# A change to a kernel

A Trainium2 kernel in raw Bass for eight cores. Each change is traced through the code before it is run; then its result is given, and at the end why.

## The inputs

From the reference program:

~~~python
D_MODEL = 1024
BATCH = 1
SEQ = 1024
DEPTH = 2
DEC_BATCH = 8
DEC_SEQ = 4
PAST_LEN = 4096
PAGE_SIZE = 128
D_CONV_A = D_MODEL // 2
D_CONV_B = D_MODEL // 2
CONV_A_WIDTH = 31
CONV_B_WIDTH = 3
N_HEADS = 8
Q_LORA = 384
KV_LORA = 256
QK_NOPE = 128
QK_ROPE = 64
V_DIM = 128
ROPE_THETA = 10000.0
SM_SCALE = (QK_NOPE + QK_ROPE) ** -0.5
Q_BLOCK = 128
D_FF = -(-8 * D_MODEL // (3 * 256)) * 256
N_CONV_LAYERS = (DEPTH + 1) // 2
N_MLA_LAYERS = DEPTH // 2
RMS_EPS = 1e-6
LN_EPS = 1e-5
kernel_name = "hybrid_conformer_shortconv_mla_decoder_step"
~~~

The reference program's inputs, by name, type and shape, before any split over the cores:

~~~text
x_prompt: float32 [1, 1024, 1024]
x_sample: float32 [8, 4, 1024]
state_conv_a: float32 [1, 8, 30, 512]
state_conv_b: float32 [1, 8, 2, 512]
cache_kv_latent: float32 [1, 320, 128, 256]
cache_k_rope: float32 [1, 320, 128, 64]
page_table: int32 [8, 32]
mix_pre_gain: float32 [2, 1024]
mix_post_gain: float32 [2, 1024]
ffn_pre_gain: float32 [2, 1024]
ffn_post_gain: float32 [2, 1024]
w_ffn_gate: float32 [2, 1024, 2816]
w_ffn_up: float32 [2, 1024, 2816]
w_ffn_down: float32 [2, 2816, 1024]
w_in_conv: float32 [1, 1024, 2560]
conv_a_w: float32 [1, 31, 512]
conv_a_b: float32 [1, 512]
ln_a_gain: float32 [1, 512]
ln_a_bias: float32 [1, 512]
conv_b_w: float32 [1, 3, 512]
w_out_conv: float32 [1, 1024, 1024]
w_in_mla: float32 [1, 1024, 704]
q_norm_gain: float32 [1, 384]
w_uq: float32 [1, 384, 1536]
kv_norm_gain: float32 [1, 256]
w_uk: float32 [1, 256, 8, 128]
w_uv: float32 [1, 256, 8, 128]
w_o_mla: float32 [1, 1024, 1024]
~~~

## The kernel

This version passes the check below. Parts that the changes do not touch are left out, as marked.

~~~python
from contextlib import ExitStack
import numpy as np
import concourse.bass as bass
from concourse import mybir
F32 = mybir.dt.float32
F32R = mybir.dt.float32r
I32 = mybir.dt.int32
U32 = mybir.dt.uint32
ALU = mybir.AluOpType
ACT = mybir.ActivationFunctionType
AX_X = mybir.AxisListType.X
CORES = 8
# ... lines 13 to 21 left out
GROUPS = 3
# ... lines 23 to 25 left out
DC = D // P
D_FF = 2816
FC = D_FF // P
# ... lines 29 to 758 left out
def out_stage(nc, c, t):
# ... lines 760 to 762 left out
    G0, G1, G2 = range(GROUPS)
    tiles = [(m, g) for m in range(EARLY) for g in range(GROUPS)] + [(m, g) for g in (G0, G1) for m in LATE] + [(m, G2) for m in LAST]
    FFN = DC
    with ExitStack() as ctx:
# ... lines 767 to 778 left out
        norm = Norm(nc, ctx, c, "out0", [(G0, "post", c.acc, DC, ROW_MIX_POST, c.acc), (G0, "pre", c.y, DC, ROW_FFN_PRE, c.acc),
                                         (G1, "post", c.acc, DC, ROW_MIX_POST, c.acc)],
# ... lines 781 to 896 left out
FFN_PAIRS = FC // 2
FIRST_UNIT, LAST_UNIT = 2, FC - 1
# ... lines 899 to 925 left out
                return [(raw[:], w_key[:, :, at:at + P])]
            return [(raw[:, :, i * ROPE:(i + 1) * ROPE], w_key[:, :, at:at + ROPE]) for i in range(2)]
        what, f = FFN_SEQ[n]
        if what == "down":
            return [(raw[:].rearrange("p k n -> p (k n)"), t["w_ffn_down"][layer][f * P:(f + 1) * P, :])]
        return [(raw[:], view[what][:, :, f * P:(f + 1) * P])]
    return views
class OwnQueries:
    PIECES = GROUPS + 1
    def __init__(self, nc, norm, c, own, stream, first, bank, space):
        sem = lambda n: nc.alloc_semaphore(f"own_{n}")
        self.norm, self.c, self.own, self.stream, self.first = norm, c, own, stream, first
        columns = lambda x: x.rearrange("p (k n) -> p k n", n=OWN_TOKENS)
        self.y = columns(space[:, 0:DC * OWN_TOKENS])
        self.bank = columns(bank[:, 0:QC * OWN_TOKENS])
        at, places = (LC + 1) * TOKENS, []
        for chunks in (QC, DC, 1):
            places.append(columns(c.acc[:].rearrange("p k n -> p (k n)")[:, at:at + chunks * OWN_TOKENS]))
            at += chunks * OWN_TOKENS
        own.acc, own.y_kept, self.rstd = places
        self.picked, self.done, self.root_picked = sem("tokens_picked"), sem("queries_done"), sem("inverse_roots_picked")
    def columns(self, g):
        cols = self.c.groups[g]
        stop = min(cols.stop, SEQ)
        pieces = [(slice(cols.start // CORES, stop // CORES), slice(OWN_FIRST - cols.start % CORES, stop - cols.start, CORES))]
        return pieces + [(slice(OWN, OWN_TOKENS), slice(SEQ - cols.start, TOKENS - cols.start))] * (cols.stop > SEQ)
    def pick(self, act, g):
        for own_columns, columns in self.columns(g):
            act.copy(self.y[:, :, own_columns], self.c.y[:, :, self.c.groups[g]][:, :, columns]).then_inc(self.picked, 1)
    def pick_root(self, dve, rstd, g):
        dve.wait_ge(self.norm.residual_dve, GROUPS)
        for own_columns, columns in self.columns(g):
            dve.tensor_copy(self.rstd[:, 0, own_columns], rstd[:, columns]).then_inc(self.root_picked, 1)
    def pick_residual(self, act):
        act.wait_ge(self.norm.residual_dve, GROUPS)
        act.wait_ge(self.picked, self.PIECES)
        act.copy(self.own.y_kept, self.y)
    def pe(self, pe):
        pe.wait_ge(self.picked, self.PIECES)
        for j in range(QC):
            n = self.first + j
            self.stream.wait_folded(pe, n)
            for k in range(DC):
                mm = pe.matmul(self.bank[:, j, :], self.c.raw[n % RAW][:, k, :], self.y[:, k, :], start=(k == 0), stop=(k == DC - 1))
        mm.then_inc(self.done, 1)
    def dve(self, dve):
        dve.wait_ge(self.done, 1)
        dve.wait_ge(self.root_picked, self.PIECES)
        dve.tensor_tensor(self.own.acc, self.bank, self.rstd.to_broadcast([P, QC, OWN_TOKENS]), ALU.mult)
HALF = DC // 2
LOW_K, HIGH_K = slice(0, HALF), slice(HALF, DC)
PARTS = ("A21", "A22", "S1", "A11", "S2", "A12", "S3", "S4")
PARTS_AT_START = ("A11", "A12", "A21", "A22", "S2", "S1", "S3", "S4")
SUM_PARTS = ("S2", "S1", "S3", "S4")
WEIGHT_SUMS = ("S1", "S3", "S2", "S4")
TOKEN_SUMS, TOKEN_SPLITS = ("T3", "T1", "T2", "T4"), ("T3", "T2", "T1", "T4")
UNIT = ("P1", "P6", "P5", "P7", "G2U", "P4", "G2G", "P2", "P3")
UNIT_AT_START = ("G2U", "G2G", "P1", "P6", "P5", "P7", "P4", "P2", "P3")
UNIT_AT_END = ("P1", "P6", "P5", "P7", "G2U", "P4", "P3", "P2", "G2G")
USED_BY = {"S2": "P6", "S1": "P5", "S3": "P7", "S4": "P3"}
USERS = {"A11": ("P1", "G2G"), "A21": ("G2U",), "A22": ("G2U", "P4"), "A12": ("G2G", "P2")}
JOINED, JOINED_AT_END = ("U2", "U3", "W", "C22", "C21", "C11", "C12"), ("U2", "U3", "W", "C22", "C21", "C12", "C11")
def part_order(f):
    return PARTS_AT_START if f == FIRST_UNIT else PARTS
def joined_order(f):
    return JOINED_AT_END if f == LAST_UNIT else JOINED
def unit_order(f):
    return UNIT_AT_END if f == LAST_UNIT else UNIT_AT_START if f == FIRST_UNIT else UNIT
def ffn_stage(nc, c, own, t):
    G = GROUPS
    G0, G1, LATE_GROUP = range(G)
    order = [(f, g) for g in range(G) for f in (0, 1)]
    at = {x: n for n, x in enumerate(order)}
    FIRST = len(order)
    def before(f, g):
        return at[f - 1, g] + 1
    def count(groups, f, g):
        return at[f, g] + 1 if f < FIRST_UNIT else FIRST + G * (f - FIRST_UNIT) + groups(f).index(g) + 1
    def silu_groups(f):
        return (G1, G0, LATE_GROUP) if f == LAST_UNIT else (LATE_GROUP, G0, G1)
    hidden_groups = silu_groups
    def split_groups(f):
        return hidden_groups(f) if f % 2 else (G0, G1, LATE_GROUP)
    down_tiles = [(q, m, g) for q in range(FFN_PAIRS - 1) for m in range(DC) for g in range(G)]
    down_tiles += [(FFN_PAIRS - 1, m, g) for g in range(G) for m in range(DC)]
    down_at = {x: n for n, x in enumerate(down_tiles)}
    LAST_DOWN = (FFN_PAIRS - 1) * DC * G
    with ExitStack() as ctx:
        sb = lambda n, s, d=F32: ctx.enter_context(nc.sbuf_tensor(n, s, d))
        sem = lambda n: nc.alloc_semaphore(n)
        ps = lambda n: ctx.enter_context(nc.psum_tensor(n, [P, 512], F32))
        hi_slots, lo_slots = c.w_hi, c.w_lo
        c.w_hi, c.w_lo = hi_slots + [sb("w_down_hi", [P, DC, P], F32R)], lo_slots + [sb("w_down_lo", [P, DC, P], F32R)]
        hidden = sb("hidden", [P, max(TOKENS, DC * OWN_TOKENS)])
        hid_hi, hid_lo = sb("hidden_hi", [P, 2, TOKENS], F32R), sb("hidden_lo", [P, 2, TOKENS], F32R)
        HALF_PAIR = HALF * PAIR
        squares_at = -(-nc.sbuf_base // 32) * 32
        squares = sb("ffn_squares", [P, max(DC * GW, 2 * HALF_PAIR + PAIR)])
        space = (squares[:, 0:DC * GW], sb("ffn_rstd", [P, GW])[:])
        gate_bank, up_bank, down_bank = [ps(f"gate_bank{g}") for g in range(G)], [ps(f"up_bank{g}") for g in range(G)], [ps(f"down_bank{j}") for j in range(2)]
        bank_a, bank_b, bank_c, side = gate_bank[G0], up_bank[G0], gate_bank[G1], up_bank[G1]
        gate_done, up_done, silu_done, hidden_set = sem("gate_done"), sem("up_done"), sem("silu_done"), sem("hidden_set")
        gate_scaled, silu_scaled = sem("gate_scaled"), sem("silu_scaled")
        hid_hi_set, hid_lo_set, down_done, down_added = sem("hidden_hi_set"), sem("hidden_lo_set"), sem("down_done"), sem("down_added")
        key_done, key_taken = sem("keys_done"), sem("keys_taken")
        part_hi, part_lo, weights_summed = sem("part_hi_set"), sem("part_lo_set"), sem("weights_summed")
        tokens_summed, sum_hi, sum_lo = sem("tokens_summed"), sem("token_sum_hi_set"), sem("token_sum_lo_set")
        unit_done, first_kept, joined = sem("unit_product_done"), sem("first_product_kept"), sem("products_joined")
        y_spilled, y_back = sem("residual_spilled"), [sem(f"residual_back{g}") for g in range(G)]
        normed, again_hi, again_lo = sem("late_group_normed"), sem("late_hi_again"), sem("late_lo_again")
        norm = Norm(nc, ctx, c, "ffn0", [(1, "pre", c.y, DC, ROW_FFN_PRE, c.acc), (2, "post", c.acc, DC, ROW_MIX_POST, c.acc),
                                         (2, "late", c.y, DC, ROW_FFN_PRE, c.y)], space, down_bank[0], folds=2)
        def summed(eng, g):
            eng.wait_ge(down_added, down_at[FFN_PAIRS - 1, DC - 1, g] + 1)
        units = [(g, "post", c.acc, DC, ROW_FFN_POST, c.acc) for g in range(G)] + [(g, "late", c.y, DC, None, c.y) for g in range(G)]
        LATE = G
        SUM_BEHIND = (4, 7, KEY_BLOCKS * G - 1)
        key_norm = Norm(nc, ctx, c, "key0", units, space, gate_bank[0], summed)
        def released(n):
            if whole_block(n):
                return stream.lo_set, stream.whole_count(n)
            what, f = FFN_SEQ[n]
            return part_lo, part_count(f, "S4" if what == "gate" else "S3")
        stream = Stream(nc, c, "ffn", ffn_views(t, 0), ffn_slot, first=2, gains=ffn_gains, whole=whole_block, released=released)
        BLOCKS = len(FFN_SEQ) + KEY_BLOCKS
        queries = OwnQueries(nc, key_norm, c, own, stream, BLOCKS, down_bank[0], hidden)
        block = ctx.enter_context(nc.Block())
        last_banks = down_bank + [bank_c, bank_b, side, up_bank[LATE_GROUP], gate_bank[LATE_GROUP]]
        key_banks = gate_bank[1:] + up_bank + down_bank[1:]
        key_tiles = [(b, g) for g in range(G) for b in range(KEY_BLOCKS)]
        block_at = {x: n for n, x in enumerate(FFN_SEQ)}
        three = down_bank + [side]
        def bank_of_down(n):
            return last_banks[(n - LAST_DOWN) % len(last_banks)] if n >= LAST_DOWN else three[n % len(three)]
        def slot_free(n):
            if n >= len(FFN_SEQ):
                return (((unit_done, unit_count(LAST_UNIT, UNIT_AT_END[-1])),) * 2 + ((down_done, len(down_tiles)),))[n - len(FFN_SEQ)]
            what, f = FFN_SEQ[n]
            if what == "down":
                if f < 2:
                    return (gate_done, up_done)[f], at[1, G - 1] + 1
                return down_done, f // 2 * DC * G
            return ()
        def unit_count(f, what):
            return len(UNIT) * (f - FIRST_UNIT) + unit_order(f).index(what) + 1
        def part_count(f, part):
            return len(PARTS) * (f - FIRST_UNIT) + part_order(f).index(part) + 1
        def weight_sum_count(f, part):
            return len(WEIGHT_SUMS) * (f - FIRST_UNIT) + WEIGHT_SUMS.index(part) + 1
        def joined_count(f, what):
            return len(JOINED) * (f - FIRST_UNIT) + joined_order(f).index(what) + 1
        def token_sum_count(what):
            return TOKEN_SUMS.index(what) + 1
        def token_split_count(what):
            return TOKEN_SPLITS.index(what) + 1
        def over(name, chunks, columns, offset):
            return nc.alloc_sbuf_tensor_at(name, [P, chunks, columns], F32R, offset=offset)[:]
        PART, QUARTER = 4 * HALF * P, 4 * HALF_PAIR
        spots = [over(f"weight_sum{j}", HALF, P, c.y_at + j * PART) for j in range(6)]
        sum_ring = [(spots[2 * j], spots[2 * j + 1]) for j in range(3)]
        at_y = c.y_at + 6 * PART
        quarters = [over(f"token_sum{j}", HALF, PAIR, at_y + j * QUARTER) for j in range(3)]
        short = over("token_sum_lo_first", HALF - 1, PAIR, at_y + 3 * QUARTER)
        in_squares = [over(f"token_sum{3 + j}", HALF, PAIR, squares_at + j * QUARTER) for j in range(2)]
        lone = over("token_sum_lo_last", 1, PAIR, squares_at + 2 * QUARTER)
        pair0, pair1 = c.groups[G0], c.groups[G1]
        whole = slice(0, HALF)
# ... lines 1093 to 1111 left out
        def _(sp):
# ... lines 1113 to 1115 left out
            for g in range(G):
# ... lines 1117 to 1120 left out
        def _(pe):
# ... lines 1122 to 1130 left out
            def down(n):
                q, m, g = down_tiles[n]
# ... lines 1133 to 1135 left out
                if n >= LAST_DOWN:
                    if n - LAST_DOWN >= len(last_banks):
                        pe.wait_ge(down_added, n - len(last_banks) + 1)
                    else:
                        pe.wait_ge(down_added, LAST_DOWN)
                        pe.wait_ge(hidden_set, count(hidden_groups, LAST_UNIT, (G0, G0, G1, G0, G1, LATE_GROUP, LATE_GROUP)[n - LAST_DOWN]))
                else:
                    if n >= len(three):
                        pe.wait_ge(down_added, n - len(three) + 1)
                    if three[n % len(three)] is side:
                        pe.wait_ge(joined, joined_count(2 * q + 2, "C12"))
# ... lines 1147 to 1163 left out
            def unit(f):
# ... lines 1165 to 1167 left out
                for what in unit_order(f):
                    if what == "P1":
                        if f == FIRST_UNIT:
                            pe.wait_ge(silu_done, count(silu_groups, f - 1, G0))
                        else:
                            pe.wait_ge(joined, joined_count(f - 1, "C11"))
                        mm = product(f, "A11", operand(LOW_K, G0), a)
                    elif what == "P2":
                        pe.wait_ge(first_kept, f - FIRST_UNIT + 1)
                        mm = product(f, "A12", operand(HIGH_K, G0), a)
                    elif what == "P6":
                        if f == FIRST_UNIT:
                            pe.wait_ge(sum_lo, token_split_count("T2"))
                        pe.wait_ge(hidden_set, count(hidden_groups, f - 1, G0))
# ... lines 1182 to 1187 left out
                    elif what == "P5":
                        if f == FIRST_UNIT:
                            pe.wait_ge(silu_done, count(silu_groups, f - 1, G1))
                            pe.wait_ge(sum_lo, token_split_count("T1"))
                        else:
                            pe.wait_ge(hidden_set, count(hidden_groups, f - 1, G1))
                        mm = product(f, "S1", token_sum("T1"), cc)
                    elif what == "P7":
                        if f == FIRST_UNIT:
                            pe.wait_ge(hidden_set, count(hidden_groups, f - 1, G1))
                            pe.wait_ge(sum_lo, token_split_count("T3"))
                        elif f % 2:
                            pe.wait_ge(down_added, f // 2 * DC * G)
                        else:
                            pe.wait_ge(joined, joined_count(f - 1, "C12"))
                        mm = product(f, "S3", token_sum("T3"), d)
                    elif what == "P3":
                        pe.wait_ge(joined, joined_count(f, "U3"))
                        mm = product(f, "S4", operand(HIGH_K, G1), d)
# ... lines 1207 to 1213 left out
                    else:
                        pe.wait_ge(hidden_set, count(hidden_groups, f - 1, LATE_GROUP))
                        if f == FIRST_UNIT + 1:
                            pe.wait_ge(again_lo, 2)
# ... lines 1218 to 1231 left out
            for q in range(1, FFN_PAIRS):
                unit(2 * q)
                for n in range(DC * G):
                    down((q - 1) * DC * G + n)
                unit(2 * q + 1)
            for n in range(LAST_DOWN, len(down_tiles)):
# ... lines 1238 to 1241 left out
            for n, (b, g) in enumerate(key_tiles):
# ... lines 1243 to 1245 left out
                if n < len(key_banks):
                    pe.wait_ge(down_added, len(down_tiles))
# ... lines 1248 to 1250 left out
                if n == 1:
                    key_norm.sum(pe, G - 1)
# ... lines 1253 to 1256 left out
        def _(act):
# ... lines 1258 to 1273 left out
            def silu_in_place(f, g):
                act.wait_ge(joined, joined_count(f, ("C11", "C12")[g]))
                act.activation(hidden[:, c.groups[g]], hidden[:, c.groups[g]], ACT.Silu).then_inc(silu_done, 1)
            def split(f, g):
                act.wait_ge(hidden_set, count(hidden_groups, f, g))
                if f >= FIRST_UNIT:
                    act.wait_ge(down_done, f // 2 * DC * G)
                act.copy(hid_hi[:, f % 2, c.groups[g]], hidden[:, c.groups[g]]).then_inc(hid_hi_set, 1)
            def keep_first(f):
                act.wait_ge(unit_done, unit_count(f, "P1"))
                act.wait_ge(hid_lo_set, count(split_groups, f - 1, G0))
# ... lines 1285 to 1302 left out
            def token_sum_high(what):
# ... lines 1304 to 1308 left out
                if what == "T1":
                    act.wait_ge(up_done, at[1, G1] + 1)
# ... lines 1311 to 1346 left out
            for f in range(FIRST_UNIT, LAST_UNIT):
# ... lines 1348 to 1358 left out
                if f % 2:
                    split(f, LATE_GROUP)
                    part_high("S2", f + 1)
                    silu_in_place(f, G0)
                    split(f, G0)
                    part_high("A12", f + 1)
                    part_high("S3", f + 1)
                    silu_in_place(f, G1)
                    split(f, G1)
                else:
                    silu_in_place(f, G0)
                    silu_in_place(f, G1)
# ... lines 1371 to 1379 left out
            silu_in_place(f, G1)
            split(f, G1)
            silu_in_place(f, G0)
            split(f, G0)
# ... lines 1384 to 1401 left out
            for g in range(G):
                key_norm.root(act, LATE + g, *((key_taken, KEY_BLOCKS * g) if g else ()))
                if g + 1 < G:
# ... lines 1405 to 1407 left out
        def _(pool):
# ... lines 1409 to 1439 left out
            for g in range(1, G):
# ... lines 1441 to 1446 left out
        def _(dve):
# ... lines 1448 to 1460 left out
            def multiply(f, g):
                up = up_bank[g][:, 0:c.widths[g]]
                if f >= FIRST_UNIT and g == G0:
                    dve.wait_ge(joined, joined_count(f, "C21"))
                    up = bank_b[:, 0:PAIR]
                elif f >= FIRST_UNIT and g == G1:
# ... lines 1467 to 1481 left out
            def join(what, f):
                a, b, cc, d = (x[:, 0:PAIR] for x in (bank_a, bank_b, bank_c, side))
                first, second = hidden[:, pair0], hidden[:, pair1]
                between = b12[:, 0, :] if f == FIRST_UNIT else hidden[:, 2 * PAIR:3 * PAIR]
                if what == "U2":
                    dve.wait_ge(unit_done, unit_count(f, "P6"))
                    dve.wait_ge(first_kept, f - FIRST_UNIT + 1)
                    dve.wait_ge(hid_lo_set, count(split_groups, f - 1, G1))
                    ins = dve.tensor_tensor(second, b, first, ALU.add)
                elif what == "U3":
                    dve.wait_ge(unit_done, unit_count(f, "P7"))
                    dve.wait_ge(joined, joined_count(f, "U2"))
                    if f == FIRST_UNIT:
                        dve.wait_ge(sum_lo, len(TOKEN_SUMS))
                    else:
                        dve.wait_ge(hid_lo_set, count(split_groups, f - 1, LATE_GROUP))
                    ins = dve.tensor_tensor(between, d, second, ALU.add)
                elif what == "W":
                    dve.wait_ge(unit_done, unit_count(f, "P5"))
                    ins = dve.tensor_tensor(second, cc, second, ALU.add)
                elif what == "C22":
                    dve.wait_ge(joined, joined_count(f, "U3"))
                    ins = dve.tensor_tensor(cc, cc, between, ALU.add)
                elif what == "C21":
                    dve.wait_ge(unit_done, unit_count(f, "P4"))
                    dve.wait_ge(joined, joined_count(f, "U3"))
                    ins = dve.tensor_tensor(b, b, between, ALU.add)
                elif what == "C11":
                    dve.wait_ge(unit_done, unit_count(f, "P2"))
                    dve.wait_ge(first_kept, f - FIRST_UNIT + 1)
                    ins = dve.tensor_tensor(first, a, first, ALU.add)
                else:
                    dve.wait_ge(unit_done, unit_count(f, "P3"))
                    dve.wait_ge(joined, joined_count(f, "W"))
                    ins = dve.tensor_tensor(second, d, second, ALU.add)
                ins.then_inc(joined, 1)
            def sum_weights(part, f):
                into = raw_part(part, f)
                ready = {"S1": ("A22",), "S3": ("A22",), "S2": ("A11",), "S4": ("A12",)}[part]
                dve.wait_ge(part_lo, max(part_count(f, x) for x in ready))
                if part == "S1":
                    dve.tensor_tensor(into, raw_part("A21", f), raw_part("A22", f), ALU.add).then_inc(weights_summed, 1)
                elif part == "S3":
                    n = block_at["gate", f]
                    dve.wait_ge(stream.landed[n % RAW], stream.landed_count(n))
                    dve.tensor_tensor(into, raw_part("A11", f), raw_part("A21", f), ALU.subtract).then_inc(weights_summed, 1)
                elif part == "S2":
                    dve.wait_ge(weights_summed, weight_sum_count(f, "S1"))
                    dve.tensor_tensor(into, raw_part("S1", f), raw_part("A11", f), ALU.subtract).then_inc(weights_summed, 1)
                else:
                    dve.wait_ge(weights_summed, weight_sum_count(f, "S2"))
                    dve.tensor_tensor(into, raw_part("A12", f), raw_part("S2", f), ALU.subtract).then_inc(weights_summed, 1)
            def token_sum_low(what):
                dve.wait_ge(sum_hi, token_split_count(what))
                if what == "T3":
                    dve.wait_ge(norm.summed, 3)
                for k, lo in sum_lo_at[what]:
                    ins = dve.tensor_tensor(lo, sum_raw[what][:, k, :], sum_hi_at[what][:, k, :].bitcast(F32), ALU.subtract)
                ins.then_inc(sum_lo, 1)
            def sum_tokens(what):
                if what == "T3":
                    norm.wait_unit(dve, 0)
                    dve.tensor_tensor(b22, b22, b12, ALU.subtract).then_inc(tokens_summed, 1)
                elif what == "T1":
                    dve.tensor_tensor(b12, b12, b11, ALU.subtract).then_inc(tokens_summed, 1)
                elif what == "T2":
                    dve.wait_ge(tokens_summed, token_sum_count("T1"))
                    dve.tensor_tensor(b11, b22, b11, ALU.add).then_inc(tokens_summed, 1)
                else:
                    dve.wait_ge(tokens_summed, token_sum_count("T2"))
                    dve.tensor_tensor(b21, b21, b11, ALU.subtract).then_inc(tokens_summed, 1)
            def late_again():
                late = c.groups[LATE_GROUP]
                for i, k in enumerate((LOW_K, HIGH_K)):
                    dve.wait_ge(again_hi, i + 1)
                    dve.tensor_tensor(c.lo[:, k, late], c.acc[:, k, late], c.hi[:, k, late].bitcast(F32), ALU.subtract).then_inc(again_lo, 1)
            def add(n):
                q, m, g = down_tiles[n]
                dve.wait_ge(down_done, n + 1)
                out, part = c.acc[:, m, c.groups[g]], bank_of_down(n)[:, 0:c.widths[g]]
                if q == 0:
                    norm.wait_group(dve, g)
                    dve.wait_ge(sum_lo, len(TOKEN_SUMS))
                    dve.wait_ge(again_lo, 2)
                    dve.tensor_copy(out, part).then_inc(down_added, 1)
                else:
                    dve.wait_ge(down_added, down_at[q - 1, m, g] + 1)
                    dve.tensor_tensor(out, out, part, ALU.add).then_inc(down_added, 1)
            norm.fold(dve, 0)
            norm.scale(dve, 0, lambda: multiply(0, 0))
            norm.fold(dve, 1)
            norm.share(dve, 0, 1)
            low(0, 0)
            multiply(1, 0)
            low(1, 0)
            norm.scale(dve, 1)
            norm.share(dve, 1, 1)
            multiply(0, 1)
            norm.share(dve, 2, 1)
            low(0, 1)
            multiply(1, 1)
            low(1, 1)
            norm.fold(dve, 2)
            for what in ("T3", "T1"):
                sum_tokens(what)
            norm.invert(dve, 2)
            scale_gate(0)
            for what in ("T2", "T4"):
                sum_tokens(what)
            scale_silu(0)
            multiply(0, LATE_GROUP)
            for k in range(DC):
                ins = dve.scalar_tensor_tensor(out=c.acc[:, k, c.groups[LATE_GROUP]], in0=c.y[:, k, c.groups[LATE_GROUP]],
                                               scalar=c.param[:, ROW_FFN_PRE + k:ROW_FFN_PRE + k + 1], in1=norm.rstd[:, 0:c.widths[LATE_GROUP]],
                                               op0=ALU.mult, op1=ALU.mult)
            ins.then_inc(normed, 1)
            low(0, LATE_GROUP)
            scale_gate(1)
            scale_silu(1)
            for part in ("S1", "S3", "S2"):
                sum_weights(part, FIRST_UNIT)
            multiply(1, LATE_GROUP)
            token_sum_low("T3")
            token_sum_low("T2")
            low(1, LATE_GROUP)
            token_sum_low("T1")
            token_sum_low("T4")
            sum_weights("S4", FIRST_UNIT)
            scale_gate(FIRST_UNIT)
            scale_silu(FIRST_UNIT)
            multiply(FIRST_UNIT, LATE_GROUP)
# ... lines 1613 to 1620 stand in the diff
                    multiply(f, LATE_GROUP)
                if f % 2:
                    sum_weights("S2", f + 1)
                    join("C11", f)
                    low(f, LATE_GROUP)
                    multiply(f, G0)
                    join("C12", f)
                    low(f, G0)
                    multiply(f, G1)
                    low(f, G1)
# ... lines 1631 to 1640 stand in the diff
                            sum_weights("S2", f + 1)
                        if n == 7:
                            sum_weights("S4", f + 1)
                    for g in split_groups(f):
                        low(f, g)
            f = LAST_UNIT
            for what in ("U2", "U3", "W", "C22", "C21", "C12"):
                join(what, f)
            multiply(f, G1)
            join("C11", f)
            low(f, G1)
            multiply(f, G0)
            low(f, G0)
            multiply(f, LATE_GROUP)
            low(f, LATE_GROUP)
            for n in range(LAST_DOWN, len(down_tiles)):
                add(n)
                if n == LAST_DOWN + DC + 2:
                    key_norm.fold(dve, 0)
                if n == LAST_DOWN + DC + 4:
                    key_norm.scale(dve, 0)
                    dve.wait_ge(y_back[0], 16)
                    key_norm.share(dve, 0, 1)
                if n == len(down_tiles) - 4:
                    key_norm.fold(dve, 1)
                if n == len(down_tiles) - 2:
                    key_norm.share(dve, LATE, 1)
            key_norm.scale(dve, 1)
            key_norm.fold(dve, 2)
            dve.wait_ge(y_back[1], 16)
            key_norm.share(dve, 1, 1)
            key_norm.share(dve, LATE + 1, 1)
            key_norm.scale(dve, 2)
            dve.wait_ge(y_back[2], 16)
            key_norm.share(dve, 2, 1)
            key_norm.share(dve, LATE + 2, 1)
            for g in range(G):
                key_norm.fold(dve, LATE + g)
                key_norm.invert(dve, LATE + g)
                queries.pick_root(dve, key_norm.rstd, g)
                for n, (b, tile_group) in enumerate(key_tiles):
                    if tile_group == g:
                        dve.wait_ge(key_done, n + 1)
                        dve.tensor_tensor(c.acc[:, b, c.groups[g]], key_banks[n % len(key_banks)][:, 0:c.widths[g]],
                                                key_norm.rstd[:, 0:c.widths[g]], ALU.mult).then_inc(key_taken, 1)
            queries.dve(dve)
        c.w_hi, c.w_lo = hi_slots, lo_slots
def half_runs(t):
    return t["cache_kv_latent"].rearrange("l n (r s) d -> (l n r) (s d)", s=RUN // 2)
def latent_stage(nc, c, own, t, k):
    with ExitStack() as ctx:
        sb = lambda n, s, d=F32: ctx.enter_context(nc.sbuf_tensor(n, s, d))
        sem = lambda n: nc.alloc_semaphore(n)
        by_cos, by_sin = sb("key_by_cos", [P, TOKENS]), sb("key_by_sin", [P, TOKENS])
        key_rows = k.key_rows
        pages, offset = sb("pages", [P, 1], I32), sb("run_offset", [P, 3])
        cos, sin, swap = sb("cos_sb", [P, TOKENS]), sb("sin_sb", [P, TOKENS]), k.swap
        rot = [ctx.enter_context(nc.psum_tensor(f"key_rotated{g}", [P, GW], F32)) for g in range(GROUPS)]
        bank = [ctx.enter_context(nc.psum_tensor(f"latent_turn{j}", [P, 512], F32)) for j in range(2)]
        key_norms = [Norm(nc, ctx, c, f"keys{g}", [(g, "plain", c.acc, LC, ROW_KVN, k.latent)],
                          (sb(f"key_squares{g}", [P, LC * GW])[:], sb(f"key_rstd{g}", [P, GW])[:]), rot[g]) for g in range(GROUPS)]
        query_norm = Norm(nc, ctx, own, "queries", [(0, "plain", own.acc, QC, ROW_QN, own.acc)])
        consts, rotated, key_set = sem("rope_consts"), sem("key_turned"), sem("key_set")
        cos_set, sin_set = sem("key_by_cos_set"), sem("key_by_sin_set")
        turned, kept, stored = sem("latent_turned"), sem("latent_kept"), c.stored
        index_landed = sem("page_table_landed")
        block = ctx.enter_context(nc.Block())
        raw = c.acc[:, LC, :]
        uses = []
        for i in range(0, QT, 2):
            uses.append(([(k.latent[:, l, (i + j) * P:(i + j + 1) * P], P, (LC * j + l) * P) for j in range(2) for l in range(LC)],
                         P, 2 * KV_LORA, k.rows[:, i:i + 2, :].rearrange("p a d -> p (a d)")))
        uses.append(([(k.latent[:, l, SEQ:TOKENS], P, l * P) for l in range(LC)], SAMPLE, KV_LORA, k.new_rows[:]))
        LATENT_USES = len(uses)
        uses.append(([(k.key[0:ROPE, i * P:(i + 1) * P], ROPE, i * ROPE) for i in range(QT)], P, QT * ROPE,
                     key_rows[:, 0:QT, :].rearrange("p a d -> p (a d)")))
        uses.append(([(k.key[0:ROPE, SEQ:TOKENS], ROPE, 0)], SAMPLE, ROPE, key_rows[0:SAMPLE, QT, :]))
        @block.scalar
        def _(act):
            for norm in key_norms + [query_norm]:
# ... lines 1721 to 2545 left out
~~~

## The check

Each version is built for the chip and then run in the instruction-level simulator with its race detector on. The run must end, and the outputs must be finite and agree with the reference within bounds. A version can fail by a data race, a semaphore race, a deadlock, NaN or inf, wrong values, a read of memory that it has not written, or a refusal by the build. The simulator fills memory that was never written with NaN and refuses most reads of bytes that still belong to an earlier tile. The race detector takes semaphore waits and drains, with what follows from them, as order. Queue order serves between TensorE's matmuls and transposes, except in the row-tile case below; on another engine it does not order a compute instruction's write after an earlier compute instruction's read, whatever the distance. It also counts as data races, when nothing orders them, two engines on one PSUM bank and 32-partition quadrant, reads included; two matmuls from different row tiles of one tiling mode into one bank and quadrant; and two Pool instructions in which different Q7 cores both read or both write the same 16 partitions, the cores being counted from each operand's start partition. A wait on an engine's compute instruction covers its earlier compute instructions. Most reads of SBUF or PSUM bytes last written under another tensor's name are refused, padding included.

## Change 1, to the kernel above

~~~diff
--- before.py
+++ after.py
@@ -1613,8 +1613,6 @@
             for f in range(FIRST_UNIT, LAST_UNIT):
                 for what in ("U2", "U3", "W", "C22", "C21"):
                     join(what, f)
-                if f == FIRST_UNIT:
-                    late_again()
                 for part in ("S1", "S3"):
                     sum_weights(part, f + 1)
                 if f > FIRST_UNIT:
@@ -1631,10 +1629,12 @@
                     sum_weights("S4", f + 1)
                 else:
                     join("C11", f)
+                    join("C12", f)
                     multiply(f, G0)
-                    join("C12", f)
                     for n in range(DC * G):
                         add((f // 2 - 1) * DC * G + n)
+                        if f == FIRST_UNIT and n == 9:
+                            late_again()
                         if n == 1:
                             multiply(f, G1)
                         if n == 3:
~~~

### Trace

1. Hunk one removes `if f == FIRST_UNIT: late_again()` from after the five joins of the loop. That call reads `c.acc` and `c.hi`, writes `c.lo` at the late columns, waits on `again_hi` and increments `again_lo` twice. Hunk two moves `join("C12", f)` ahead of `multiply(f, G0)` in the even branch; it touches the `side` bank, `hidden` pair 1 and `joined`. It also puts `late_again()` after `add` when `f == FIRST_UNIT and n == 9`.

2. Join order for f = 2. `joined_order(2)` is JOINED: U2, U3, W, C22, C21, C11, C12, so the counts are 1 to 7. The program issues the five joins, then C11, then C12. C11 is still the sixth increment and C12 the seventh. For the even units 4 to 20 the counts advance by 7 each unit, and the relative order is again unchanged. The numbering holds.

3. Does the earlier C12 create a cycle? It waits on `unit_done` for P3, which in UNIT_AT_START is the ninth product, and on `joined` for W, the third join. P3 waits for `joined_count(f, "U3")`, which is 2, and P2 waits on `first_kept`, fed from ACT. `keep_first` waits on P1 and on `hid_lo_set` of unit f-1. None of these waits printed here needs `multiply(f, G0)` of the same unit. In a middle trip, f = 10, the products are in UNIT order with P3 last, and its printed wait is again for U3. No cycle shows through `multiply`.

4. Data of the moved join: C12 computes `second, d, second`. `second` is `hidden[:, pair1]`, last written by W, whose wait is in the join itself. `multiply(f, G0)` takes `bank_b[:, 0:PAIR]` behind C21. The left-out rest of it cannot be read. `silu_in_place(f, G1)` on ACT waits for C12's count before touching pair 1, and `down` on PE waits for `joined_count(2 * q + 2, "C12")` before reusing `side`. The earlier join therefore only makes these waits ready sooner.

5. Now `late_again`. Its waits are `again_hi` at 1 and 2, and each of its two `tensor_tensor` instructions ends in `.then_inc(again_lo, 1)`. Who waits on `again_lo`? On PE, `pe.wait_ge(again_lo, 2)` stands in unit 3. On DVE, `add` has it.

6. Trace f = 2 by hand on DVE. The odd test is false, so the even branch runs: C11, C12, `multiply(2, G0)`, then `for n in range(DC * G)` with DC = 8 and G = 3, 24 trips. Trip n = 0 calls `add((2 // 2 - 1) * 24 + 0)`, which is `add(0)`. `down_tiles[0]` is (0, 0, 0), so q = 0.

7. Inside `add(0)`: it waits `down_done` at 1, then since `q == 0` runs `norm.wait_group(dve, g)`, `dve.wait_ge(sum_lo, len(TOKEN_SUMS))` and `dve.wait_ge(again_lo, 2)`. Before the change both increments had been issued after C21. Now the only DVE call is after `add(9)`, ten `add` calls later.

8. Could anything else raise `again_lo` to 2 before that? Every printed increment of it is in `late_again`, defined and called on DVE; the helper is called once, at n == 9. Some PE, ACT and Pool lines are left out, but the low half is formed only by this helper in the printed lines, and the value 2 equals its own two increments. `again_lo` is made in this stage by `sem("late_lo_again")`.

9. Consequence: the DVE queue is in order, so `wait_ge(again_lo, 2)` in `add(0)` blocks everything behind it, including trips 1 to 9 and `late_again` itself. The semaphore stays at 0. `down_added` never reaches 1.

10. The other engines: PE issues `down(0)` to `down(2)` into `three`, then `down(3)` waits `down_added` at 1 and stops there. Unit 3 is behind it. ACT's later splits for f = 3 need `hidden_set` counts that come from DVE, so ACT stops too. No printed path frees DVE.

11. A possible race from placing the `c.lo` write late: unit 3 on PE still waits `again_lo` at 2, and `add`, which overwrites `c.acc`, would at n = 2 reach the late columns of chunk 0 before `late_again` reads them. That corruption would be the second fault, but the blocked wait in `add(0)` prevents it from being reached.

12. Ranking: the self-wait on DVE is certain on every schedule, and precedes the overwrite of `c.acc`. The moved C12 shows no fault in the printed lines. The forecast is that the run stops in a deadlock with DVE waiting on `again_lo` in the first `add`.

Verdict before the run: it deadlocks (chance of passing: 2 in 100).

### Result

The version deadlocked.

~~~text
DeadlockException: Deadlock detected!
simulate(): machine quiescent with 30 timeline(s) still parked — deadlock:
  core 0 I-10212: parked on SemWait { wait: SyncWait { sync_type: semaphore, id: 115, ant_name: Some("weights_summed"), wait_mode: sem_ge_imm, wait_value: Some(7), wait_reg: None }, receive_overhead_ns: 4 }
  core 0 I-11203: parked on SemWait { wait: SyncWait { sync_type: semaphore, id: 113, ant_name: Some("part_hi_set"), wait_mode: sem_ge_imm, wait_value: Some(13), wait_reg: None }, receive_overhead_ns: 35 }
  core 0 I-11740: parked on SemWait { wait: SyncWait { sync_type: semaphore, id: 128, ant_name: Some("late_lo_again"), wait_mode: sem_ge_imm, wait_value: Some(2), wait_reg: None }, receive_overhead_ns: 7 }
[cut]
~~~

## Trying a fix

Steps 7 to 9 found it: `late_lo_again` at 2 is the wait in `add(0)`, ahead of its own increments. `weights_summed` 7 and `part_hi_set` 13 are S2 of unit 3, whose sum also sits behind that `add`. `late_again` must precede the loop.

~~~diff
--- before.py
+++ after.py
@@ -1632,8 +1632,8 @@
                     join("C12", f)
                     multiply(f, G0)
+                    if f == FIRST_UNIT:
+                        late_again()
                     for n in range(DC * G):
                         add((f // 2 - 1) * DC * G + n)
-                        if f == FIRST_UNIT and n == 9:
-                            late_again()
                         if n == 1:
                             multiply(f, G1)
~~~

Both increments of `again_lo` now precede `add(0)`, and `c.acc` is read before any `add` overwrites its late columns. The call stays later than before the change, behind C11, C12 and `multiply(f, G0)`, none of which waits on it in the printed lines. The counts are unchanged. The remaining risk is a left-out wait that needs `again_lo` earlier, or one in `multiply` on which the moved C12 depended; both look unlikely. Chance of passing: 88 in 100.

The patched version passed the check.

The run confirms that both increments ahead of the loop free the first `add`, and that the earlier C12 passes with the new place; neither was tested alone, nor was the patched version run on a chip. The fault is cured. The patch gives up the place of `late_again` behind the first ten adds, but keeps it behind C11, C12 and `multiply(f, G0)`. The cause's "must precede the loop" holds only while tile order and the `q == 0` wait stay as printed.

## Why change 1 failed

The deciding rule is the code's own order on one queue, together with the Trainium skill's PSUM page, where the VectorE queue is strict FIFO: an instruction behind a blocked wait cannot supply the count that the wait needs. Before the change, `late_again()` was issued right after the C21 join, so both increments came ahead of the first `add` and its wait was always met. A chip would hang too (not run).

The trace in hindsight. The forecast of a deadlock was right. Step 7 decided it, with step 6 supplying the first trip and step 9 the closed loop.

Step 8's single source of `again_lo` and step 10's account of ACT partly rested on left-out lines. The message shows a waiter at `weights_summed` 7, likely ACT, so ACT probably stopped at the S2 part of unit 3, before the splits that step 10 names. Step 4 left part of `multiply` open; the patched version keeps the moved C12, which settles that doubt for the simulator.

Step 11's possible second fault, the overwrite of `c.acc` at n = 2, cannot arise in the patched version, where `late_again` reads those columns before the loop begins.

To carry over. When a block that increments a semaphore is moved later on an in-order queue, check every wait for that semaphore on the same queue between the old place and the new one, conditional waits inside called helpers included. A wait for it on another engine closes the same kind of cycle if this queue, before the new place, needs a count that the other engine gives only after that wait. Check as well that nothing between the two places overwrites what the block reads.
